# Reordered MoE weight-unit stream: small-expert output units split around the big up product, with turn, gather, selection and drain steps moved to match

A Trainium2 kernel in raw Bass, reviewed for correctness before it was run.

## The reference

~~~python
import jax, jax.numpy as jnp
from jax import lax
import numpy as np
D_MODEL = 1024
BATCH = 1
SEQ = 256
DEPTH = 2
N_A_LAYERS = DEPTH // 2
RET_HEADS = D_MODEL // 256
RET_DK = 256
RET_DV = 512
RET_CHUNK = 128
ATT_HEADS = D_MODEL // 128
ATT_HD = 128
MOBA_BLOCK = 256
MOBA_TOPK = 3
MOBA_QCHUNK = 16
D_FF = 2816
N_EXPERTS = 8
MOE_TOP_K = 2
D_FF_EXPERT = 3584
ALPHA = (2 * DEPTH) ** 0.25
BETA = (8 * DEPTH) ** -0.25
LN_EPS = 1e-5
GN_EPS = 1e-6
NEG_INF = -1e30
kernel_name = 'hybrid_retnet_moba_yoco_moe'
def layer_norm(x, g, b):
    xf = x.astype(jnp.float32)
    mu = jnp.mean(xf, -1, keepdims=True)
    var = jnp.mean(jnp.square(xf - mu), -1, keepdims=True)
    return ((xf - mu) * lax.rsqrt(var + LN_EPS) * g + b).astype(x.dtype)
def swiglu(x, w_in, w_out):
    gate, up = jnp.split(x @ w_in, 2, axis=-1)
    return (jax.nn.silu(gate) * up) @ w_out
def moe_swiglu(x, router, w_in, w_out):
    B, T, D = x.shape
    xt = x.reshape(B * T, D)
    logits = (xt @ router).astype(jnp.float32)
    top_v, top_i = lax.top_k(logits, MOE_TOP_K)
    top_w = jax.nn.softmax(top_v, axis=-1)
    gates = jnp.sum(jax.nn.one_hot(top_i, N_EXPERTS, dtype=jnp.float32) * top_w[..., None], axis=1)
    out = jnp.zeros_like(xt)
    for e in range(N_EXPERTS):
        out = out + gates[:, e:e + 1].astype(x.dtype) * swiglu(xt, w_in[e], w_out[e])
    return out.reshape(B, T, D)
def retention(x, w_in, gn_g, gn_b, w_out):
    B, T, _ = x.shape
    H, DK, DV, C = RET_HEADS, RET_DK, RET_DV, RET_CHUNK
    n = T // C
    q, k, v, g = jnp.split(x @ w_in, [H * DK, 2 * H * DK, 2 * H * DK + H * DV], axis=-1)
    def to_chunks(t, d):
        return t.astype(jnp.float32).reshape(B, n, C, H, d).transpose(1, 0, 3, 2, 4)
    qc = to_chunks(q, DK)
    kc = to_chunks(k * DK ** -0.5, DK)
    vc = to_chunks(v, DV)
    lg = jnp.log1p(-jnp.exp2(-5.0 - jnp.arange(H, dtype=jnp.float32)))
    i = jnp.arange(C)
    rel = i[:, None] - i[None, :]
    inner_decay = jnp.where(rel >= 0, jnp.exp(jnp.maximum(rel, 0) * lg[:, None, None]), 0.0)
    q_decay = jnp.exp((i + 1) * lg[:, None])[..., None]
    k_decay = jnp.exp((C - 1 - i) * lg[:, None])[..., None]
    chunk_decay = jnp.exp(C * lg)[:, None, None]
    def step(state, inp):
        qi, ki, vi = inp
        att = jnp.einsum('bhid,bhjd->bhij', qi, ki) * inner_decay
        y = (jnp.einsum('bhij,bhjv->bhiv', att, vi)
             + jnp.einsum('bhid,bhdv->bhiv', qi * q_decay, state))
        state = state * chunk_decay + jnp.einsum('bhjd,bhjv->bhdv', ki * k_decay, vi)
        return state, y
    s0 = jnp.zeros((B, H, DK, DV), jnp.float32)
    _, ys = lax.scan(step, s0, (qc, kc, vc))
    y = ys.transpose(1, 0, 3, 2, 4).reshape(B, T, H, DV)
    mu = jnp.mean(y, -1, keepdims=True)
    var = jnp.mean(jnp.square(y - mu), -1, keepdims=True)
    yn = ((y - mu) * lax.rsqrt(var + GN_EPS)).reshape(B, T, H * DV) * gn_g + gn_b
    return (jax.nn.silu(g) * yn.astype(x.dtype)) @ w_out
def shared_kv(h, kv_w):
    B, T, _ = h.shape
    k, v = jnp.split(h @ kv_w, 2, axis=-1)
    nb = -(-T // MOBA_BLOCK)
    pad = nb * MOBA_BLOCK - T
    def to_heads(t):
        t = t.reshape(B, T, ATT_HEADS, ATT_HD).transpose(0, 2, 1, 3)
        return jnp.pad(t, ((0, 0), (0, 0), (0, pad), (0, 0)))
    kp, vp = to_heads(k), to_heads(v)
    k_mean = kp.reshape(B, ATT_HEADS, nb, MOBA_BLOCK, ATT_HD).mean(axis=3)
    return kp, vp, k_mean
def moba_attention(x, w_q, w_out, kp, vp, k_mean):
    B, T, _ = x.shape
    H, HD, BL = ATT_HEADS, ATT_HD, MOBA_BLOCK
    nb = k_mean.shape[2]
    ks = min(MOBA_TOPK, nb)
    scale = HD ** -0.5
    slopes = jnp.exp2(-8.0 / H * (jnp.arange(H, dtype=jnp.float32) + 1.0))
    q = (x @ w_q).reshape(B, T, H, HD).transpose(0, 2, 1, 3)
    gate = jnp.einsum('bhtd,bhnd->bhtn', q, k_mean).astype(jnp.float32)
    qblk = jnp.arange(T) // BL
    past = jnp.arange(nb)[None, :] < qblk[:, None]
    _, sel = lax.top_k(jnp.where(past, gate, NEG_INF), ks)
    kb = kp.reshape(B, H, nb, BL, HD)
    vb = vp.reshape(B, H, nb, BL, HD)
    gather = jax.vmap(jax.vmap(lambda blocks, ix: blocks[ix]))
    offs = jnp.arange(BL)
    def attend(c):
        t0 = c * MOBA_QCHUNK
        blk = t0 // BL
        tq = t0 + jnp.arange(MOBA_QCHUNK)
        qc = lax.dynamic_slice_in_dim(q, t0, MOBA_QCHUNK, axis=2)
        ic = lax.dynamic_slice_in_dim(sel, t0, MOBA_QCHUNK, axis=2)
        kg, vg = gather(kb, ic), gather(vb, ic)
        sg = jnp.einsum('bhqd,bhqnkd->bhqnk', qc, kg).astype(jnp.float32) * scale
        kpos = ic[..., None] * BL + offs
        dist_g = (tq[None, None, :, None, None] - kpos).astype(jnp.float32)
        sg = sg - slopes[None, :, None, None, None] * dist_g
        sg = jnp.where((ic < blk)[..., None], sg, NEG_INF)
        ko = lax.dynamic_slice_in_dim(kp, blk * BL, BL, axis=2)
        vo = lax.dynamic_slice_in_dim(vp, blk * BL, BL, axis=2)
        so = jnp.einsum('bhqd,bhkd->bhqk', qc, ko).astype(jnp.float32) * scale
        opos = blk * BL + offs
        dist_o = (tq[:, None] - opos[None, :]).astype(jnp.float32)
        so = so - slopes[None, :, None, None] * dist_o[None, None]
        so = jnp.where((opos[None, :] <= tq[:, None])[None, None], so, NEG_INF)
        s_all = jnp.concatenate([sg.reshape(B, H, MOBA_QCHUNK, ks * BL), so], axis=-1)
        p = jax.nn.softmax(s_all, axis=-1).astype(vp.dtype)
        pg = p[..., :ks * BL].reshape(B, H, MOBA_QCHUNK, ks, BL)
        po = p[..., ks * BL:]
        return (jnp.einsum('bhqnk,bhqnkd->bhqd', pg, vg)
                + jnp.einsum('bhqk,bhkd->bhqd', po, vo))
    outs = lax.map(attend, jnp.arange(T // MOBA_QCHUNK))
    o = outs.transpose(1, 0, 3, 2, 4).reshape(B, T, H * HD)
    return o @ w_out
def setup_inputs(seed: int = 0) -> dict:
    key = jax.random.key(seed)
    ks = jax.random.split(key, 16)
    D = D_MODEL
    n_a = N_A_LAYERS
    n_b = DEPTH - n_a
    n_dense = (DEPTH + 1) // 2
    n_moe = DEPTH // 2
    qk_w = RET_HEADS * RET_DK
    v_w = RET_HEADS * RET_DV
    def nrm(k, shape, scale):
        return jax.random.normal(k, shape, jnp.float32) * scale
    x = nrm(ks[0], (BATCH, SEQ, D), 1.0)
    ln_g = 1.0 + nrm(ks[1], (DEPTH, 2, D), 0.02)
    ln_b = nrm(ks[2], (DEPTH, 2, D), 0.02)
    col_scale = jnp.concatenate([jnp.ones((2 * qk_w,), jnp.float32),
                                 jnp.full((v_w,), BETA, jnp.float32),
                                 jnp.ones((v_w,), jnp.float32)])
    ret_w_in = nrm(ks[3], (n_a, D, 2 * qk_w + 2 * v_w), D ** -0.5) * col_scale
    ret_gn_g = 1.0 + nrm(ks[4], (n_a, v_w), 0.02)
    ret_gn_b = nrm(ks[5], (n_a, v_w), 0.02)
    ret_w_out = nrm(ks[6], (n_a, v_w, D), BETA * v_w ** -0.5)
    kv_scale = jnp.concatenate([jnp.ones((D,), jnp.float32), jnp.full((D,), BETA, jnp.float32)])
    kv_w = nrm(ks[7], (D, 2 * ATT_HEADS * ATT_HD), D ** -0.5) * kv_scale
    moba_w_q = nrm(ks[8], (n_b, D, ATT_HEADS * ATT_HD), D ** -0.5)
    moba_w_out = nrm(ks[9], (n_b, ATT_HEADS * ATT_HD, D), BETA * D ** -0.5)
    ffn_w_in = nrm(ks[10], (n_dense, D, 2 * D_FF), D ** -0.5)
    ffn_w_out = nrm(ks[11], (n_dense, D_FF, D), BETA * D_FF ** -0.5)
    moe_router = nrm(ks[12], (n_moe, D, N_EXPERTS), D ** -0.5)
    moe_w_in = nrm(ks[13], (n_moe, N_EXPERTS, D, 2 * D_FF_EXPERT), D ** -0.5)
    moe_w_out = nrm(ks[14], (n_moe, N_EXPERTS, D_FF_EXPERT, D), BETA * D_FF_EXPERT ** -0.5)
    return {'x': x, 'ln_g': ln_g, 'ln_b': ln_b,
            'ret_w_in': ret_w_in, 'ret_gn_g': ret_gn_g, 'ret_gn_b': ret_gn_b, 'ret_w_out': ret_w_out,
            'kv_w': kv_w, 'moba_w_q': moba_w_q, 'moba_w_out': moba_w_out,
            'ffn_w_in': ffn_w_in, 'ffn_w_out': ffn_w_out,
            'moe_router': moe_router, 'moe_w_in': moe_w_in, 'moe_w_out': moe_w_out}
def reference(x, ln_g, ln_b, ret_w_in, ret_gn_g, ret_gn_b, ret_w_out, kv_w, moba_w_q, moba_w_out,
              ffn_w_in, ffn_w_out, moe_router, moe_w_in, moe_w_out):
    h = x
    kp = vp = k_mean = None
    for layer in range(DEPTH):
        if layer < N_A_LAYERS:
            mix = retention(h, ret_w_in[layer], ret_gn_g[layer], ret_gn_b[layer], ret_w_out[layer])
        else:
            j = layer - N_A_LAYERS
            mix = moba_attention(h, moba_w_q[j], moba_w_out[j], kp, vp, k_mean)
        h = layer_norm(ALPHA * h + mix, ln_g[layer, 0], ln_b[layer, 0])
        if layer % 2 == 0:
            f = swiglu(h, ffn_w_in[layer // 2], ffn_w_out[layer // 2])
        else:
            f = moe_swiglu(h, moe_router[layer // 2], moe_w_in[layer // 2], moe_w_out[layer // 2])
        h = layer_norm(ALPHA * h + f, ln_g[layer, 1], ln_b[layer, 1])
        if layer == N_A_LAYERS - 1:
            kp, vp, k_mean = shared_kv(h, kv_w)
    return h
_drawn_inputs = setup_inputs
def setup_inputs(seed=0):
    import zlib
    import numpy as np
    out = dict(_drawn_inputs(seed))
    spreads = {}
    factors = {'ret_gn_g': 7.605, 'ret_gn_b': 8.0}
    for name, (base, spread) in spreads.items():
        noise = np.random.default_rng([zlib.crc32(name.encode()), seed]).standard_normal(out[name].shape)
        drawn = base * np.exp(spread * noise) if base else spread * noise
        out[name] = __import__('jax').numpy.asarray(drawn.astype(out[name].dtype))
    for name, factor in factors.items():
        out[name] = (out[name] * factor).astype(out[name].dtype)
    return out
~~~

## The kernel before

This version passed the check below.

Parts that the change does not touch are left out, as marked.

~~~python
import math
from contextlib import ExitStack
import concourse.bass as bass
import concourse.mybir as mybir
ALU = mybir.AluOpType
ACT = mybir.ActivationFunctionType
AX = mybir.AxisListType
F32 = mybir.dt.float32
F32R = mybir.dt.float32r
U32 = mybir.dt.uint32
I32 = mybir.dt.int32
P = 128
BANK = 512
RAW = 6
SPLIT = 3
AHEAD = 3
UNIT = 2048
PIECES = 4
WARM = (10, 12)
ROUTER_WARM = (12, 3, 6, 3)
ALIGN = 512
LN_EPS, GN_EPS = 1e-5, 1e-6
NEVER = 3e38
def build(nc, x, ln_g, ln_b, ret_w_in, ret_gn_g, ret_gn_b, ret_w_out, kv_w, moba_w_q, moba_w_out,
          ffn_w_in, ffn_w_out, moe_router, moe_w_in, moe_w_out, out):
    _, SEQ, D = x.shape
    T = SEQ // P
    KD = D // P
    DEPTH = ln_g.shape[0]
    ALPHA = (2 * DEPTH) ** 0.25
    RH = D // 256
    VW = ret_w_out.shape[1]
    DV = VW // RH
    RIN = ret_w_in.shape[2]
    AH = D // P
    FF = ffn_w_out.shape[1]
    FB = 256
    NFB = FF // FB
    EX = moe_router.shape[2]
    EFF = moe_w_out.shape[2]
    NEB = EFF // BANK
    assert T == 2 and KD == 8 and DV == BANK and NFB % 2 == 1 and EX == 8
    U_RET_IN = 0
    U_RET_OUT = U_RET_IN + RIN // BANK * 2
    U_FFN = U_RET_OUT + VW // P // 2
    U_KVQ = U_FFN + 3 * NFB
    U_ATT_OUT = U_KVQ + 3 * D // BANK * 2
    U_MOE = U_ATT_OUT + KD // 2
    MRAW = 8
    MSPLIT = 4
    JOB_UNITS = 42
    JOBS = EX
    W = 2 * BANK
    BLOCK_UNITS = [4, 4, 4, 2]
    BIG_STREAM = [(part, b, q) for part, b in (("gate", 0), ("up", 0), ("gate", 1), ("out", 0), ("up", 1), ("gate", 2),
                                               ("out", 1), ("up", 2), ("gate", 3), ("up", 3), ("out", 2), ("out", 3))
                  for q in range(BLOCK_UNITS[b])]
    assert EFF == 3 * W + BANK and len(BIG_STREAM) == JOB_UNITS and U_MOE % SPLIT == 0 and JOB_UNITS % RAW == 0
    HALF = P // 2
    POSITION = [0, 4, 1, 5, 2, 6, 3, 7]
    FIRST_SMALL = 4
    SMALL = [position >= FIRST_SMALL for position in POSITION]
    BIGS, SMALLS = SMALL.count(False), SMALL.count(True)
    FIRST_KEY = 1 << 14
    assert not SMALL[0] and SMALL[-1]
    BIG_SILU = {3: (0, 0), 4: (0, 1), 11: (1, 0), 12: (1, 1), 23: (2, 0), 24: (2, 1), 33: (3, 0)}
    BIG_MUL = {7: (0, 0), 8: (0, 1), 19: (1, 0), 20: (1, 1), 31: (2, 0), 32: (2, 1), 35: (3, 0)}
    BIG_TURN = {8: (0, 0), 10: (0, 1), 20: (1, 0), 22: (1, 1), 32: (2, 0), 34: (2, 1), 37: (3, 0)}
    BIG_LO = {9: (0, 0), 11: (0, 1), 21: (1, 0), 23: (1, 1), 33: (2, 0), 35: (2, 1), 38: (3, 0)}
    def units_of(j, part, b):
        return [(j, part, b, q) for q in range(BLOCK_UNITS[b])]
    LAST = len(BLOCK_UNITS) - 1
    STREAM, START = [], {}
    for pair in range(JOBS // 2):
        for b in range(LAST + 1):
            big, small = 2 * pair, 2 * pair + 1
            end = pair == JOBS // 2 - 1 and b == LAST
            START[big, b] = len(STREAM)
            small_out = units_of(small, "out", b - 1) if b else units_of(small - 2, "out", LAST) if pair else []
            STREAM += units_of(big, "gate", b) + small_out[:2 if end else None] + units_of(big, "up", b)
            START[small, b] = len(STREAM)
            if b < LAST:
                STREAM += units_of(small, "gate", b) + units_of(big, "out", b) + units_of(small, "up", b)
            else:
                STREAM += units_of(small, "gate", b) + units_of(small, "up", b) + units_of(big, "out", b)
            if end:
                STREAM += small_out[2:] + units_of(small, "out", b)
    END = {(j, part, b): n for n, (j, part, b, q) in enumerate(STREAM)}
    assert len(STREAM) == len(set(STREAM)) == JOBS * JOB_UNITS
    BIG_BLOCKS = [(j, b) for j in range(0, JOBS, 2) for b in range(LAST + 1)]
    SMALL_BLOCKS = [(j + 1, b) for j, b in BIG_BLOCKS]
    BIG_HALVES = [(j, b, half) for j, b in BIG_BLOCKS for half in range(BLOCK_UNITS[b] // 2)]
    SILU_AT = {END[j, "gate", b] + half: (j, b, half) for j, b, half in BIG_HALVES}
    MUL_AT = {END[j, "up", b] + half: (j, b, half) for j, b, half in BIG_HALVES}
    TURN_AT = {END[j, "up", b] + 1 + 2 * half: (j, b, half) for j, b, half in BIG_HALVES}
    LO_AT = {END[j, "up", b] + 2 + 2 * half: (j, b, half) for j, b, half in BIG_HALVES}
    GATE_AT = {END[j, "gate", b]: (j, b) for j, b in SMALL_BLOCKS}
    GATE_TURN_AT = {END[j, "gate", b] + 2: (j, b) for j, b in SMALL_BLOCKS}
    UP_AT = {END[j, "up", b]: (j, b) for j, b in SMALL_BLOCKS}
    UP_TURN_AT = {END[j, "up", b] + 1: (j, b) for j, b in SMALL_BLOCKS}
    SMALL_MUL_AT = {END[j, "up", b] + 2: (j, b) for j, b in SMALL_BLOCKS}
    SMALL_HI_AT = {END[j, "up", b] + 2: (j, b) for j, b in SMALL_BLOCKS}
    SMALL_LO_AT = {END[j, "up", b] + 3: (j, b) for j, b in SMALL_BLOCKS}
    GATHER_AT = {START[j, b] + i: (pair, k) for pair in range(1, JOBS // 2)
                 for k, (j, b, i) in enumerate([(2 * pair - 2, 1, 5), (2 * pair - 2, 1, 7), (2 * pair - 2, 1, 9),
                                                (2 * pair - 1, 1, 5), (2 * pair - 1, 1, 7), (2 * pair - 1, 1, 9),
                                                (2 * pair - 2, 2, 5), (2 * pair - 2, 2, 7)])}
    SEL_AT = {START[j - j % 2, 2] + 1 + 3 * (j % 2): j for j in range(JOBS)}
    Y_AT = {END[j, "out", LAST] + j % 2: j for j in range(JOBS - 1)}
    SCATTER_AT = {END[j, "out", LAST] + (4 + 4 * t if SMALL[j] else 3 + 3 * t): (j, t) for j in range(JOBS - 2) for t in range(T)}
    SCATTER_AT.update({END[JOBS - 2, "out", LAST] + 3 + t: (JOBS - 2, t) for t in range(T)})
    ADD_AT = {n + 1: jt for n, jt in SCATTER_AT.items()}
    FIRST_GATHER = 5
    assert len(GATHER_AT) == KD * (JOBS // 2 - 1) and max(ADD_AT) == len(STREAM) and max(SMALL_LO_AT) < len(STREAM)
    QK_DRAINED = 4 + RH
    DR_XT = [0, QK_DRAINED + RH, QK_DRAINED + RH + 4, QK_DRAINED + RH + 14]
    FILLED_XT = [0, 4, 8, 12]
    ret_in = ret_w_in.rearrange("a (k p) n -> p (a k) n", p=P)
    ret_out = ret_w_out.rearrange("a (k p) n -> p (a k) n", p=P)
    kv_in = kv_w.rearrange("(k p) n -> p k n", p=P)
    q_in = moba_w_q.rearrange("a (k p) n -> p (a k) n", p=P)
    att_out = moba_w_out.rearrange("a (k p) n -> p (a k) n", p=P)
    ffn_in = ffn_w_in.rearrange("a (k p) n -> p (a k) n", p=P)
    ffn_out = ffn_w_out.rearrange("a (k p) n -> p (a k) n", p=P)
    moe_in = moe_w_in.rearrange("a e (k p) n -> p (a e k) n", p=P)
    moe_out = moe_w_out.rearrange("a e (k p) n -> p (a e k) n", p=P)
    router_in = moe_router.rearrange("a (k p) n -> p (a k) n", p=P)
    x_rows = x.rearrange("b (t p) d -> p (b t) d", p=P)
    out_rows = out.rearrange("b (t p) d -> p (b t) d", p=P)
    KVQ_DRAINED = DR_XT[2] + 4
    LAST_SUM = [U_FFN - 1, U_KVQ - 1, U_MOE - 1]
    IN_SLOTS = 24
    QK_UNITS = 8
    ctx = ExitStack()
    with ctx:
        def sem(name):
            return ctx.enter_context(nc.semaphore(name))
        map_at = [(nc.sbuf_base + 31) // 32 * 32]
        def place(name, shape, dt=F32, at=None):
            size = (math.prod(shape[1:]) * 4 + 31) // 32 * 32
            line = ALIGN if size >= ALIGN else 32
            start = (map_at[0] + line - 1) // line * line if at is None else at
            assert start + size <= nc.sbuf_usable_end, name
            if at is None:
                map_at[0] = start + size
            return nc.alloc_sbuf_tensor_at(name, shape, dt, offset=start), start
        raw, _ = place("raw", [P, RAW, UNIT])
        whi, _ = place("whi", [P, SPLIT, UNIT], F32R)
        wlo, _ = place("wlo", [P, SPLIT, UNIT], F32R)
        h, _ = place("h", [P, T, D])
        xT_hi, xT_at = place("xT_hi", [P, KD, SEQ], F32R)
        xT_lo, _ = place("xT_lo", [P, KD, SEQ], F32R)
        xT, _ = place("xT", [P, KD, SEQ], at=xT_at)
        ident, _ = place("ident", [P, P])
        eps, _ = place("eps", [P, 2])
        row_sum, _ = place("row_sum", [P, T])
        neg_mean, _ = place("neg_mean", [P, T])
        square_sum, _ = place("square_sum", [P, T])
        std, _ = place("std", [P, T])
        spare, _ = place("spare", [P, 1])
        rstd, _ = place("rstd", [P, T])
        router, _ = place("router", [P, KD, EX])
        iota_expert, _ = place("iota_expert", [P, EX])
        area = map_at[0]
        qkT, _ = place("qkT", [P, 2 * KD, SEQ])
        zT_hi, zT_at = place("zT_hi", [P, VW // P, SEQ], F32R)
        vals, vals_at = place("vals", [P, RH, T, DV])
        zT_lo, _ = place("zT_lo", [P, VW // P, SEQ], F32R, at=vals_at)
        gated, _ = place("gated", [P, RH, T, DV])
        decay, _ = place("decay", [P, RH, SEQ])
        attT, _ = place("attT", [P, 2, 3 * P])
        gn, _ = place("gn", [P, 2, 2, DV])
        normed, _ = place("normed", [P, T, DV])
        gstats, _ = place("gstats", [P, T, 6])
        gmv, _ = place("gmv", [P, T, 2])
        gstd, _ = place("gstd", [P, T])
        grstd, _ = place("grstd", [P, T])
        map_at[0] = area
        ln_gb, ln_gb_at = place("ln_gb", [P, 2, D])
        ones, _ = place("ones", [P, P])
        before, _ = place("before", [P, P])
        iota_slot, _ = place("iota_slot", [P, P])
        iota_twice, _ = place("iota_twice", [P, 2, HALF])
        merge, _ = place("merge", [P, HALF])
        key_low, _ = place("key_low", [P, EX])
        capacity, _ = place("capacity", [P, EX])
        key_limit, _ = place("key_limit", [P, EX])
        past, past_at = place("past", [P, T, SEQ])
        assert map_at[0] <= zT_at
        shared = map_at[0]
        centred, _ = place("centred", [P, T, D], at=shared)
        act2, _ = place("act2", [P, 2 * FB])
        hid2, _ = place("hid2", [P, 2 * FB])
        fT_hi, _ = place("fT_hi", [P, 2, 2, SEQ], F32R)
        fT_lo, _ = place("fT_lo", [P, 2, 2, SEQ], F32R)
        att_v, _ = place("att_v", [P, D // BANK, T, BANK])
        kqT, _ = place("kqT", [P, 2 * KD, SEQ])
        prob, _ = place("prob", [P, T, AH, SEQ])
        pT, _ = place("pT", [P, 2, 3 * P])
        neg_max, _ = place("neg_max", [P, T, AH])
        psum_p, _ = place("psum_p", [P, T, AH])
        inv_p, _ = place("inv_p", [P, T, AH])
        map_at[0] = shared
        h_hi, _ = place("h_hi", [P, T, D], F32R)
        h_lo, _ = place("h_lo", [P, T, D], F32R)
        xg_big = [place(f"xg_big{i}", [P, KD, 2, P], F32R, at=xT_at + i * 8192)[0] for i in range(2)]
        y_hi = [place(f"y_hi{i}", [P, D], F32R, at=xT_at + i * 8192)[0] for i in range(2)]
        y_lo = [place(f"y_lo{i}", [P, D], F32R, at=xT_at + i * 8192 + 4096)[0] for i in range(2)]
        ln_last, _ = place("ln_last", [P, 2, D], at=xT_at)
        whi_more, _ = place("whi_more", [P, UNIT], F32R, at=ln_gb_at)
        xg_again, _ = place("xg_again", [P, KD, 2, P], F32R, at=ln_gb_at)
        wlo_more, _ = place("wlo_more", [P, UNIT], F32R)
        xg_small = [place(f"xg_small{i}", [P, KD, P], F32R)[0] for i in range(2)]
        act4, act4_at = place("act4", [P, W])
        rows4, _ = place("rows4", [P, W], at=act4_at)
        act_small, _ = place("act_small", [P, BANK], at=past_at)
        gT_hi, gT_at = place("gT_hi", [P, 8, P], F32R)
        gT_last, _ = place("gT_last", [P, 8, P], F32R, at=gT_at)
        gT_lo, gT_lo_at = place("gT_lo", [P, 8, P], F32R)
        gT_small, gT_small_at = place("gT_small", [P, 8, P], F32R)
        y_hi_last, _ = place("y_hi_last", [P, D], F32R, at=gT_lo_at)
        y_lo_last, _ = place("y_lo_last", [P, D], F32R, at=gT_small_at)
        sel, _ = place("sel", [P, 2, T, 2 * P], F32R)
        selT = [place(f"selT{i}", [P, T * P], F32R)[0] for i in range(2)]
        logits, _ = place("logits", [P, T, EX])
        top, _ = place("top", [P, T, 8])
        top_i, _ = place("top_i", [P, T, 8], U32)
        top_f, _ = place("top_f", [P, 2, T])
        hot, _ = place("hot", [P, 2, T, EX])
        hot_w, _ = place("hot_w", [P, 2, T, EX])
        member, _ = place("member", [P, T, EX])
        two, _ = place("two", [P, 4, T])
        slot_expert, _ = place("slot_expert", [P, T, EX])
        gate_expert, _ = place("gate_expert", [P, T, EX])
        slot_of, _ = place("slot_of", [P, T, 2 * EX])
        gate_of, _ = place("gate_of", [P, T, 1 + EX])
        key, _ = place("key", [P, EX])
        key_sorted, _ = place("key_sorted", [P, EX])
        expert_at, _ = place("expert_at", [P, EX], U32)
        expert_f, _ = place("expert_f", [P, EX])
        is_at, _ = place("is_at", [P, EX, EX])
        by_position, _ = place("by_position", [P, T, EX, EX])
        excess, _ = place("excess", [P, EX])
        most, _ = place("most", [P, 1])
        over, _ = place("over", [P, 1], I32)
        more_raw, _ = place("more_raw", [P, MRAW - RAW, UNIT])
        ps = ctx.enter_context(nc.psum_tensor("ps", [P, 8, BANK], F32))
        landed = [sem(f"landed{i}") for i in range(MRAW)]
        first_piece = [sem(f"first_piece{i}") for i in range(PIECES - 1)]
        first_hi = sem("first_hi")
        first_lo = sem("first_lo")
        hi_done = sem("hi_done")
        lo_done = sem("lo_done")
        unit_used = sem("unit_used")
        x_landed = sem("x_landed")
        gn_landed = [sem(f"gn_landed{i}") for i in range(RH)]
        ln_landed = [sem(f"ln_landed{i}") for i in range(4)]
        router_landed = sem("router_landed")
        stored = sem("stored")
        zeroed = sem("zeroed")
        tables = sem("tables")
        rel_ready = sem("rel_ready")
        decay_exp = sem("decay_exp")
        decay_ready = sem("decay_ready")
        filled = sem("filled")
        act_drained = sem("act_drained")
        dve_drained = sem("dve_drained")
        score_done = sem("score_done")
        att_ready = sem("att_ready")
        silu_g = sem("silu_g")
        ret_y = sem("ret_y")
        gn_var = sem("gn_var")
        gn_std = sem("gn_std")
# ... lines 274 to 372 left out
        MOE_UNITS = JOBS * JOB_UNITS
        U_AGAIN = U_MOE + MOE_UNITS
# ... lines 375 to 380 left out
        def landings(slot, n):
            dense = len([u for u in range(U_MOE) if u % RAW == slot])
            return dense + len([i for i in range(n) if moe_slot(i) == slot])
        def moe_split(n):
            s = n % MSPLIT
# ... lines 386 to 390 left out
        def moe_source(part, b, q, e):
            if part == "out":
                return moe_out[:, bass.ds(e * (EFF // P) + 8 * b + 2 * q, 2), :], 2
            col = (part == "up") * EFF + b * W
            if b < 3:
                return moe_in[:, bass.ds(e * KD + 2 * q, 2), bass.ds(col, W)], 2
# ... lines 397 to 413 left out
        GATHERS = gathers(JOBS // 2)
        BIG_COPIES = KD * (JOBS // 2 - 1)
        block = ctx.enter_context(nc.Block())
        @block.sync
        def _(sp):
# ... lines 419 to 453 left out
            for pair in range(AH // 2):
                for i, w in enumerate((kv_in, q_in)):
                    load_unit(sp, U_KVQ + 2 + 2 * pair + i, 0, w[:, 0:KD, pair * FB:(pair + 1) * FB], KD)
            value_units(10, 1)
# ... lines 458 to 465 left out
            experts = {0: 0}
            for n, (j, part, b, q) in enumerate(STREAM):
                if n == RAW:
                    sp.wait_ge(h_ready, T * 2 + 1)
# ... lines 470 to 491 left out
        def _(pool):
            def load_gn(head):
                cols = slice(head * DV, (head + 1) * DV)
                for n, w in enumerate((ret_gn_g, ret_gn_b)):
                    pool.dma_start(gn[:, head % 2, n, :], w[0:1, cols].partition_broadcast(P)
                                   ).then_inc(gn_landed[head], 16)
            def load_ln(n):
                for k, w in enumerate((ln_g, ln_b)):
                    pool.dma_start((ln_last if n == 3 else ln_gb)[:, k, :], w[n // 2:n // 2 + 1, n % 2, :].partition_broadcast(P)
                                   ).then_inc(ln_landed[n], 16)
# ... lines 502 to 553 left out
            for n in (1, 2):
                pool.wait_ge(h_ready, T * n)
                load_ln(n)
            def select(q, t, small, position):
                if small:
                    dst, table = sel[:, q % 2, t, P:2 * P], iota_twice[:, :, :].rearrange("p a n -> p (a n)")
                else:
                    dst, table = sel[:, q % 2, t, 0:P], iota_slot[:, :]
                pool.tensor_scalar(dst, table, slot_of[:, t, position:position + 1], None,
                                   ALU.is_equal).then_inc(sel_ready, 1)
            pool.wait_ge(slots_ready, 1)
            for pair in range(1, JOBS // 2):
                if pair >= 2:
                    pool.wait_ge(selT_done, 2 * pair - 2)
                for t in range(T):
                    for j in (2 * pair, 2 * pair + 1):
                        select(pair, t, SMALL[j], POSITION[j])
            pool.wait_ge(unit_used, U_MOE + END[JOBS - 2, "up", 1] + 1)
            load_ln(3)
        @block.scalar
        def _(act):
# ... lines 575 to 666 left out
            def drain_fT(b, buf=0):
                if b is None:
                    act.wait_ge(fT_done, 1)
                    nc.scalar.activation(fT_hi[:, buf], bank(2, 2), ACT.Copy).then_inc(fT_hi_done, 1)
# ... lines 671 to 674 left out
            def ffn_pair(r, first=False, last=False):
                for half in range(2):
                    u, b = U_FFN + 2 + 3 * half, 2 * r + half + 1
                    split_hi(act, u + AHEAD, r)
                    drain_fT(None if first and half == 0 else b - 1)
                    unit_done(act, u, r)
                    nc.scalar.activation(act2[:, :], ps[:, 6 * (1 - half), :], ACT.Silu).then_inc(f_silu, 1)
# ... lines 682 to 778 left out
            def big_drains(n):
                if n in SILU_AT:
                    j, b, half = SILU_AT[n]
                    moe_unit_done(END[j, "gate", b])
                    if blocks(j, b) > 1:
                        act.wait_ge(up_turned, blocks(j, b) - 1)
                    silu_gate(half)
                if n in TURN_AT:
                    j, b, half = TURN_AT[n]
                    act.wait_ge(big_turned, 7 * (j // 2) + 2 * b + half + 1)
                    hidden_hi(half, turn_bank(j, b, half))
            def small_drains(n):
                if n in GATE_TURN_AT:
                    j, b = GATE_TURN_AT[n]
                    w = BLOCK_UNITS[b] * P
                    act.wait_ge(gate_turned, blocks(j, b))
                    if blocks(j, b) > 1:
                        act.wait_ge(small_lo, blocks(j, b) - 1)
                    nc.scalar.activation(act_small[:, 0:w], ps[:, 0, 0:w], ACT.Silu).then_inc(small_silu, 1)
                if n in SMALL_HI_AT:
                    j, b = SMALL_HI_AT[n]
                    c = 2 * BLOCK_UNITS[b]
                    moe_unit_done(n)
# ... lines 802 to 827 left out
            for n in range(MOE_UNITS):
# ... lines 829 to 831 left out
                small_drains(n)
                if n in SEL_AT:
                    copy_selT(SEL_AT[n], 3)
                if n in (1, 5):
                    if n == 1:
# ... lines 837 to 877 left out
        def _(dve):
# ... lines 879 to 894 left out
            def drain_columns(u, dst, at, scale):
                unit_done(dve, u, 0)
                nc.vector.tensor_scalar(dst, bank(at, 2), scale, None, ALU.mult).then_inc(dve_drained, 1)
            def norm_mean(n, t):
                if n < 3:
# ... lines 900 to 903 left out
                    then(nc.vector.scalar_tensor_tensor(out=h[:, t, :], in0=h[:, t, :], scalar=ALPHA,
                                                        in1=ps[:, 2 + 2 * t:4 + 2 * t, :].rearrange("p b n -> p (b n)"),
                                                        op0=ALU.mult, op1=ALU.add, accum_out=row_sum[:, t:t + 1]))
                nc.vector.tensor_scalar(neg_mean[:, t:t + 1], row_sum[:, t:t + 1], -1.0 / D, None,
                                        ALU.mult).then_inc(ln_mean, 1)
                dve.wait_ge(ln_mean, T * n + t + 1)
# ... lines 910 to 1006 left out
            def drain_fT(b, buf=0):
                if b is None:
                    dve.wait_ge(fT_hi_done, 1)
                    lo_of(fT_lo[:, buf], bank(2, 2), fT_hi[:, buf]).then_inc(fT_lo_done, 1)
# ... lines 1011 to 1014 left out
            def ffn_pair(r, first=False, last=False):
                for half in range(2):
                    u, b = U_FFN + 2 + 3 * half, 2 * r + half + 1
                    split_lo(dve, u + AHEAD, r)
                    drain_fT(None if first and half == 0 else b - 1)
                    unit_done(dve, u + 1, r)
                    dve.wait_ge(f_silu, b + 1)
# ... lines 1022 to 1057 left out
            def probabilities(pair):
                dve.wait_ge(p_exp, 2 * T * (pair + 1))
                then(nc.vector.reciprocal(inv_p[:, :, 2 * pair:2 * pair + 2], psum_p[:, :, 2 * pair:2 * pair + 2]))
                for t in range(T):
                    for head in (2 * pair, 2 * pair + 1):
                        p = prob[:, t, head, 0:P * (t + 1)]
                        ins = nc.vector.tensor_scalar(p, p, inv_p[:, t, head:head + 1], None, ALU.mult)
                ins.then_inc(p_ready, 1)
            def copy_pT(head):
# ... lines 1067 to 1109 left out
            def experts_of(t):
# ... lines 1111 to 1114 left out
                for k in range(2):
                    ins = nc.vector.tensor_scalar(hot[:, k, t, :], iota_expert[:, :], top_f[:, k, t:t + 1], None,
                                                  ALU.is_equal)
                then(ins)
# ... lines 1119 to 1136 left out
            for t in range(T):
                slots(t)
                nc.vector.tensor_scalar(sel[:, 0, t, 0:P], iota_slot[:, :], slot_expert[:, t, 0:1], None,
                                        ALU.is_equal).then_inc(sel_first, 1)
            for g in (1, 3):
# ... lines 1142 to 1169 left out
            def see_excess():
                then(nc.vector.tensor_tensor(excess[:, :], key_sorted[:, :], key_limit[:, :], ALU.subtract))
                then(nc.vector.tensor_reduce(most[:, :], excess[:, :], AX.X, ALU.max))
                nc.vector.tensor_scalar(over[:, :], most[:, :], 0.0, None, ALU.is_ge).then_inc(over_ready, 1)
            def weigh_experts():
                dve.wait_ge(gap_exp, 1)
                then(nc.vector.tensor_scalar(two[:, 2, :], two[:, 1, :], 1.0, None, ALU.add))
                then(nc.vector.reciprocal(two[:, 2, :], two[:, 2, :]))
                then(nc.vector.tensor_tensor(two[:, 3, :], two[:, 1, :], two[:, 2, :], ALU.mult))
# ... lines 1179 to 1181 left out
            def place_gates():
                then(to_positions(gate_of[:, :, 1:1 + EX], gate_expert))
                then(nc.vector.tensor_copy(gate_of[:, :, 0:1], gate_of[:, :, 1 + POSITION[-1]:2 + POSITION[-1]]))
            def add_scattered(scatters, t, gate, row_sums=None, at=6):
                dve.wait_ge(scattered, scatters + t + 1)
                nc.vector.scalar_tensor_tensor(out=h[:, t, :], in0=ps[:, at:at + 2, :].rearrange("p b n -> p (b n)"),
                                               scalar=gate, in1=h[:, t, :],
                                               op0=ALU.mult, op1=ALU.add, accum_out=row_sums).then_inc(summed, 1)
            def hidden_lo(half, at):
# ... lines 1191 to 1194 left out
            def big_drains(n):
                if n in LO_AT:
                    j, b, half = LO_AT[n]
                    dve.wait_ge(big_hi, 7 * (j // 2) + 2 * b + half + 1)
                    hidden_lo(half, turn_bank(j, b, half))
                if n in MUL_AT:
                    j, b, half = MUL_AT[n]
                    dve.wait_ge(unit_used, U_MOE + END[j, "up", b] + 1)
                    dve.wait_ge(big_silu, 7 * (j // 2) + 2 * b + half + 1)
                    times_up(half)
            def small_drains(n):
                if n in SMALL_LO_AT:
                    j, b = SMALL_LO_AT[n]
                    c = 2 * BLOCK_UNITS[b]
                    gT = gT_small_of(j, b)
                    dve.wait_ge(small_hi, blocks(j, b))
                    lo_of(gT[:, 0:c, HALF:P], act_small[:, 0:c * HALF].rearrange("p (c n) -> p c n", c=c),
                          gT[:, 0:c, 0:HALF]).then_inc(small_lo, 1)
                if n in SMALL_MUL_AT:
                    j, b = SMALL_MUL_AT[n]
                    w = BLOCK_UNITS[b] * P
                    dve.wait_ge(small_silu, blocks(j, b))
# ... lines 1217 to 1224 left out
            for n in range(MOE_UNITS + 1):
# ... lines 1226 to 1229 left out
                elif n == 2:
                    for t in range(T):
                        nc.vector.tensor_scalar(sel[:, 0, t, P:2 * P], iota_twice[:, :, :].rearrange("p a n -> p (a n)"),
                                                slot_of[:, t, POSITION[1]:POSITION[1] + 1], None,
                                                ALU.is_equal).then_inc(sel_second, 1)
                elif n == START[0, 1] + 4:
                    weigh_experts()
                elif n == START[0, 1] + 6:
                    place_gates()
                elif n == START[0, 2] + 4:
                    see_excess()
                if n - 1 in Y_AT:
# ... lines 1242 to 1254 left out
            with dve.If(more > 0):
                with dve.Fori(0, JOBS) as p:
# ... lines 1257 to 1259 left out
                    for t in range(T):
                        nc.vector.tensor_scalar(sel[:, 0, t, 0:P], iota_slot[:, :], slot_of[:, t, bass.ds(EX + p, 1)],
                                                None, ALU.is_equal).then_inc(sel_again, 1)
                    for i in range(AHEAD):
                        again_lo(p, i)
# ... lines 1265 to 1285 left out
        def _(pe):
# ... lines 1287 to 1356 left out
            def out_product_end(units, chunks, next_stage, chunks_ready):
                for t in range(T):
                    for u, (a_hi, a_lo) in zip(units, chunks):
                        if t == 0:
                            unit_ready(u)
                            if u == units[-1]:
                                pe.wait_ge(*chunks_ready)
                        elif u == units[-1] and len(units) > 2:
                            transposes_x(next_stage, 0)
                        elif u == units[-1]:
                            out_product_tile(u, t, a_hi, a_lo, False, False, (0,))
                            transposes_x(next_stage, 0)
                        halves = (1,) if t == 1 and u == units[-1] and len(units) == 2 else (0, 1)
                        last = out_product_tile(u, t, a_hi, a_lo, False, u == units[-1], halves)
                        if t == 1:
# ... lines 1372 to 1501 left out
            def transposes_p(head):
                pe.wait_ge(p_ready, head // 2 + 1)
                for c, piece in enumerate((prob[:, 0, head, 0:P], prob[:, 1, head, 0:P], prob[:, 1, head, P:SEQ])):
                    last = pe.transpose(ps[:, 6 + head % 2, c * P:(c + 1) * P], piece, ident[:, :])
                last.then_inc(pT_done, 1)
# ... lines 1507 to 1566 left out
            def gather_step(k, dst, chosen, w):
                for s, src in enumerate((h_hi, h_lo)):
                    for t in range(T):
                        last = pe.matmul(dst[:, s * w:(s + 1) * w], src[:, t, k * P:(k + 1) * P], chosen[:, t, 0:w],
# ... lines 1571 to 1604 left out
            def big_product(part, b, q, x, hi, lo):
# ... lines 1606 to 1612 left out
                else:
                    for k, half, col in pieces(b, q):
                        w = slice(col, col + BANK)
                        last = passes(ps[:, 2 * (part == "up") + half, :], x[:, k, 0, :], x[:, k, 1, :],
                                      hi[:, w], lo[:, w], k == 0, k == KD - 1)
                last.then_inc(unit_used, 1)
# ... lines 1619 to 1623 left out
            def big_unit(n):
                j, part, b, q = STREAM[n]
                if q == 0 and part == "gate":
                    if b == 0 and j > 0:
                        pe.wait_ge(big_copied, KD * (j // 2))
                    if blocks(j, b) > 1:
                        pe.wait_ge(small_silu, blocks(j, b) - 1)
                        pe.wait_ge(gate_copied, 7 * (j // 2) + 2 * b)
                    if gathered_by(START[j, b]):
                        pe.wait_ge(small_copied, gathered_by(START[j, b]))
                if q == 0 and part == "up" and blocks(j, b) > 1:
                    pe.wait_ge(small_mul, blocks(j, b) - 1)
                    pe.wait_ge(up_copied, 7 * (j // 2) + 2 * b)
# ... lines 1637 to 1644 left out
            def big_turn(n):
                if n in TURN_AT:
                    j, b, half = TURN_AT[n]
                    pe.wait_ge(big_mul, 7 * (j // 2) + 2 * b + half + 1)
                    hidden_turn(half, turn_bank(j, b, half))
# ... lines 1650 to 1652 left out
            def small_unit(n):
                j, part, b, q = STREAM[n]
                hi, lo = moe_split(n)
                if q == 0 and part == "gate":
                    pe.wait_ge(big_silu, halves(j, b))
                    if b == 0:
                        pe.wait_ge(small_copied, gathers(j // 2 + 1) if j > 1 else 2)
                    elif gathered_by(START[j, b]):
                        pe.wait_ge(small_copied, gathered_by(START[j, b]))
                if q == 0 and part == "up":
                    if b == LAST:
                        pe.wait_ge(big_mul, halves(j, b))
# ... lines 1665 to 1677 left out
                else:
                    for k, half, col in pieces(b, q):
                        last = both(ps[:, 2 * (part == "up") + half, :], xg_small[j // 2 % 2][:, k, :],
                                    hi[:, col:col + BANK], lo[:, col:col + BANK], k == 0, k == KD - 1)
                last.then_inc(unit_used, 1)
# ... lines 1683 to 1687 left out
            def small_turn(n):
                if n in GATE_TURN_AT:
                    j, b = GATE_TURN_AT[n]
                    pe.wait_ge(gate_copied, halves(j, b))
                    turn_merged(rows4, 0, 2 * BLOCK_UNITS[b]).then_inc(gate_turned, 1)
# ... lines 1693 to 1707 left out
            for n in range(MOE_UNITS):
                if n < 4:
                    pe.wait_ge((first_act, first_dve)[n % 2], n // 2 + 1)
                if n == 4:
                    pe.wait_ge(experts_sorted, 1)
                if SMALL[STREAM[n][0]]:
                    small_unit(n)
                else:
# ... lines 1716 to 1720 left out
                if n in SCATTER_AT:
# ... lines 1722 to 1726 left out
                    scatter(t, selT[j % 2], y_hi[j // 2 % 2], y_lo[j // 2 % 2], scatter_bank(j, t))
                if n in SEL_AT:
                    j = SEL_AT[n]
                    if SMALL[j]:
                        pe.wait_ge(selT_ready, j)
# ... lines 1732 to 1738 left out
            with pe.If(more > 0):
                with pe.Fori(0, JOBS) as p:
# ... lines 1741 to 1749 left out
                    turn_sel(sel[:, 0, :, 0:P], 7)
                    big = BIGS + p
                    for i in range(JOB_UNITS):
                        part, b, q = BIG_STREAM[i]
                        if q == 0 and part == "gate":
                            pe.wait_ge(big_silu, 7 * big + 2 * b)
                        if q == 0 and part == "up":
                            pe.wait_ge(big_mul, 7 * big + 2 * b)
                        if part == "out" and q % 2 == 0:
                            pe.wait_ge(big_lo, 7 * big + 2 * b + q // 2 + 1)
                        pe.wait_ge(lo_done, U_AGAIN + i + 1 + JOB_UNITS * p)
                        big_product(part, b, q, xg_again, whi[:, i % SPLIT, :], wlo[:, i % SPLIT, :])
                        if i in BIG_TURN:
                            b, half = BIG_TURN[i]
                            pe.wait_ge(big_mul, 7 * big + 2 * b + half + 1)
                            pe.wait_ge(big_lo, 7 * big + 2 * b + half)
                            hidden_turn(half, 6)
            jobs = JOBS * more
# ... lines 1768 to 1771 left out
_INS = ['x', 'ln_g', 'ln_b', 'ret_w_in', 'ret_gn_g', 'ret_gn_b', 'ret_w_out', 'kv_w', 'moba_w_q', 'moba_w_out',
        'ffn_w_in', 'ffn_w_out', 'moe_router', 'moe_w_in', 'moe_w_out']
def kernel(**inputs):
# ... lines 1775 to 1779 left out
    for name in _INS:
        a = np.ascontiguousarray(inputs[name])
        arrays[f"in_{name}"] = a
        args.append(nc.dram_tensor(f"in_{name}", a.shape, mybir.dt.from_np(a.dtype), kind="ExternalInput").ap())
    args.append(nc.dram_tensor("out_h", inputs["x"].shape, F32, kind="ExternalOutput").ap())
# ... lines 1785 to 1788 left out
~~~

## The change

The change rebalances the paired-expert MoE stream. In the wide blocks, half of the previous small-expert output units run before the big "up" units and half after, so that independent TensorE work covers the drains of both gate and up. In the last block all of these units follow the up units, except in the final pair, where half are kept for the tail. The transposes, hidden-state drains, gathers and selection transposes move to fit the new gaps, and the small expert's gate turn, multiply and hi/lo drains each happen one unit earlier.

~~~diff
--- before.py
+++ after.py
@@ -76,37 +76,40 @@
             big, small = 2 * pair, 2 * pair + 1
             end = pair == JOBS // 2 - 1 and b == LAST
             START[big, b] = len(STREAM)
             small_out = units_of(small, "out", b - 1) if b else units_of(small - 2, "out", LAST) if pair else []
-            STREAM += units_of(big, "gate", b) + small_out[:2 if end else None] + units_of(big, "up", b)
-            START[small, b] = len(STREAM)
+            mid = len(small_out) // 2
             if b < LAST:
+                STREAM += units_of(big, "gate", b) + small_out[:mid] + units_of(big, "up", b) + small_out[mid:]
+                START[small, b] = len(STREAM)
                 STREAM += units_of(small, "gate", b) + units_of(big, "out", b) + units_of(small, "up", b)
             else:
+                STREAM += units_of(big, "gate", b) + units_of(big, "up", b) + small_out[:mid if end else None]
+                START[small, b] = len(STREAM)
                 STREAM += units_of(small, "gate", b) + units_of(small, "up", b) + units_of(big, "out", b)
             if end:
-                STREAM += small_out[2:] + units_of(small, "out", b)
+                STREAM += small_out[mid:] + units_of(small, "out", b)
     END = {(j, part, b): n for n, (j, part, b, q) in enumerate(STREAM)}
     assert len(STREAM) == len(set(STREAM)) == JOBS * JOB_UNITS
     BIG_BLOCKS = [(j, b) for j in range(0, JOBS, 2) for b in range(LAST + 1)]
     SMALL_BLOCKS = [(j + 1, b) for j, b in BIG_BLOCKS]
     BIG_HALVES = [(j, b, half) for j, b in BIG_BLOCKS for half in range(BLOCK_UNITS[b] // 2)]
     SILU_AT = {END[j, "gate", b] + half: (j, b, half) for j, b, half in BIG_HALVES}
     MUL_AT = {END[j, "up", b] + half: (j, b, half) for j, b, half in BIG_HALVES}
-    TURN_AT = {END[j, "up", b] + 1 + 2 * half: (j, b, half) for j, b, half in BIG_HALVES}
-    LO_AT = {END[j, "up", b] + 2 + 2 * half: (j, b, half) for j, b, half in BIG_HALVES}
+    TURN_AT = {END[j, "up", b] + 2 + half: (j, b, half) for j, b, half in BIG_HALVES}
+    LO_AT = {END[j, "up", b] + 3 + half: (j, b, half) for j, b, half in BIG_HALVES}
     GATE_AT = {END[j, "gate", b]: (j, b) for j, b in SMALL_BLOCKS}
-    GATE_TURN_AT = {END[j, "gate", b] + 2: (j, b) for j, b in SMALL_BLOCKS}
+    GATE_TURN_AT = {END[j, "gate", b] + 1: (j, b) for j, b in SMALL_BLOCKS}
     UP_AT = {END[j, "up", b]: (j, b) for j, b in SMALL_BLOCKS}
     UP_TURN_AT = {END[j, "up", b] + 1: (j, b) for j, b in SMALL_BLOCKS}
-    SMALL_MUL_AT = {END[j, "up", b] + 2: (j, b) for j, b in SMALL_BLOCKS}
-    SMALL_HI_AT = {END[j, "up", b] + 2: (j, b) for j, b in SMALL_BLOCKS}
-    SMALL_LO_AT = {END[j, "up", b] + 3: (j, b) for j, b in SMALL_BLOCKS}
+    SMALL_MUL_AT = {END[j, "up", b] + 1: (j, b) for j, b in SMALL_BLOCKS}
+    SMALL_HI_AT = {END[j, "up", b] + 1: (j, b) for j, b in SMALL_BLOCKS}
+    SMALL_LO_AT = {END[j, "up", b] + 2: (j, b) for j, b in SMALL_BLOCKS}
     GATHER_AT = {START[j, b] + i: (pair, k) for pair in range(1, JOBS // 2)
-                 for k, (j, b, i) in enumerate([(2 * pair - 2, 1, 5), (2 * pair - 2, 1, 7), (2 * pair - 2, 1, 9),
+                 for k, (j, b, i) in enumerate([(2 * pair - 2, 1, 6), (2 * pair - 2, 1, 8), (2 * pair - 2, 1, 9),
                                                 (2 * pair - 1, 1, 5), (2 * pair - 1, 1, 7), (2 * pair - 1, 1, 9),
-                                                (2 * pair - 2, 2, 5), (2 * pair - 2, 2, 7)])}
-    SEL_AT = {START[j - j % 2, 2] + 1 + 3 * (j % 2): j for j in range(JOBS)}
+                                                (2 * pair - 2, 2, 6), (2 * pair - 2, 2, 8)])}
+    SEL_AT = {START[j - j % 2, 2] + 1 + 2 * (j % 2): j for j in range(JOBS)}
     Y_AT = {END[j, "out", LAST] + j % 2: j for j in range(JOBS - 1)}
     SCATTER_AT = {END[j, "out", LAST] + (4 + 4 * t if SMALL[j] else 3 + 3 * t): (j, t) for j in range(JOBS - 2) for t in range(T)}
     SCATTER_AT.update({END[JOBS - 2, "out", LAST] + 3 + t: (JOBS - 2, t) for t in range(T)})
     ADD_AT = {n + 1: jt for n, jt in SCATTER_AT.items()}
~~~

## The check

The check is the build for the chip, then a run in the instruction-level simulator with its race detector on. The run must end, and the outputs must be finite and agree with the reference within bounds. The ways it can end:

A. it passes
B. a data race: two accesses to the same memory (SBUF, PSUM or DRAM) that nothing orders, a PSUM bank conflict among them
C. a semaphore race: a wait that different increments can meet, or an increment or clear that is not ordered with a wait and can change what the wait sees
D. deadlock or hang: instructions wait on each other for ever, whether the build finds the cycle, the simulator stops, or the run times out
E. NaN or inf turns up in an output or on the way
F. wrong values: finite, but they differ from the reference by more than the check allows
G. a read of memory that was never written or still holds another tile's data, or an access out of bounds
H. the build refuses the kernel: no space, an operand or instruction that the hardware rules do not allow, or a check of the builder such as low-precision accumulation
I. the chip stops the program with an error

## The review, before the run

Stream arithmetic. Pair 0 has 82 units, pairs 1 and 2 have 84 each, and the final pair has 86. That is 336 = 8·42, so the length assertion holds. `GATHER_AT` offsets (6, 8, 9), (5, 7, 9), (6, 8) stay distinct and give 24 entries. `max(ADD_AT)` is END[6,"out",3]+5 = 331+5 = 336, and `max(SMALL_LO_AT)` is 331. The build-time assertions hold.

Big path. For pair 0, block 1, the gate is 20–23, small out 24–25, up 26–29, small out 30–31 and small gate 32–35.
- Multiplies fall at 29 and 30, turns at 31 and 32, lo at 32 and 33. The big out starts at 36 and waits on `big_lo`.
- The tightest case is pair 0, block 0: up ends at 7, turns at 9 and 10, lo at 10 and 11, out at 12. No wait points ahead of its producer, so no cycle appears.

`act4`/`rows4` alias. The big turn reads `act4` no later than END[up]+3. The small gate ends at END[up]+4 or later, so a drain that waits for that unit follows the turn in PE order. In the other direction, the SiLU waits on `up_turned`. Safe.

Last block. Big up now starts two units after the block start. The previous small up turn and multiply fall on the block's first unit, and PE waits `small_mul` before writing the up banks. Safe.

Small gate. The turn one unit after the gate waits `gate_copied`. The SiLU waits `gate_turned` and the previous `small_lo`. Safe.

Selection. The small copy through bank 3 moves from START+4 to START+3, and up moves from START+8 to START+6. The guard for the up bank is not shown, which leaves some doubt.

Scatter. The small scatter moves with END[small,"out",3] to 95 and 99 in pair 1. The next small out is at 108. This looks clear.

The least trusted place is `SMALL_HI_AT`, moved from END[up]+2 to END[up]+1, in the last small block.
- The final pair's tail is small gate 326–327, small up 328–329, big out 330–331, held-back small out of block 2 at 332–333, and small out of block 3 at 334–335.
- `gT_small` still holds block 2's hidden state until unit 333, so block 3's hidden state needs another buffer. That is `gT_last`, declared `at=gT_at`, which is the memory of `gT_hi`.
- Big out units 330 and 331 read `gT_hi`. With two chunks per unit, q=0 reads chunks 0–1 and q=1 reads chunks 2–3.
- The ACT hi drain covers `c = 2 * BLOCK_UNITS[b]` = 4 chunks, 0–3, so it overlaps both units.

The visible guard before that write is `moe_unit_done(n)`, where n is the drain's own position. Before the change n was 331, so ACT waited for the last reader of `gT_hi`. Now n is 330, so ACT waits only for the q=0 unit, and unit 331 may still be reading chunks 2–3.

The other dependency does not close this. The multiply that feeds the hi drain needs `up_turned`. That turn belongs to position 330 (`UP_TURN_AT` = END+1), so PE issues it before unit 331. Splitting at iteration 330 with four slots requires only unit 330.

PE has nothing to stop at for unit 331 either: the `big_lo` wait for its half was met at q=0, and its weights were split earlier. The ACT write and the PE read of the same SBUF bytes are therefore unordered. They plausibly overlap in time, since the multiply and hi copy are short beside a multi-pass output unit.

`SMALL_LO_AT` moved to 331. It writes the other half of each chunk after `small_hi`, and that does not imply unit 331 is complete, so it has the same exposure.

Earlier small blocks do not suffer: their preceding small out has finished before the new hidden state is written. Only the last block of the last pair depends on the exact unit number. If the simulator did not report the race, the big expert's last output chunks could be computed from overwritten data. Numerics, shapes and dtypes are otherwise unchanged.

Chances: A 9%, B 82%, C 1%, D 4%, E 0.5%, F 2%, G 0.5%, H 0.5%, I 0.5%.

Forecast: B

## The result

The version failed with a data race.

~~~text
RaceCondition: Single-core race (core 0)
WRITE(gT_last_119) without proper synchronization with prior op READ(gT_hi_118) which is PE instruction #6988, but this WRITE is only synchronized with PE instructions through #6983.
Prior Instruction I-16573 :  PE Matmult out=[dt.float32@ps_set+2560:[[4096, 128], [1, 512]]] in=[dt.float32r@wlo_more_112_set+512:[[2048, 128], [1, 512]], dt.float32r@gT_hi_118_set+256:[[1024, 128], [1, 128]]] start_tensor_calc=False stop_tensor_calc=False tile_size=(128, 128) tile_position=(0, 0) 
Current Instruction I-6895 : ACT Activation wait:S[small_mul]>=16 out=[dt.float32r@gT_last_119_set:[[1024, 128], [128, 4], [1, 64]]] in=[dt.float32@act_small_117_set:[[512, 128], [1, 256]], 0, 1, 0] func=ActivationFunctionType.Copy  update:S[small_hi]++1
~~~

## The repair

A later version passed the same check. Against the failing version:

~~~diff
--- before.py
+++ after.py
@@ -212,19 +212,19 @@
         ln_last, _ = place("ln_last", [P, 2, D], at=xT_at)
         whi_more, _ = place("whi_more", [P, UNIT], F32R, at=ln_gb_at)
         xg_again, _ = place("xg_again", [P, KD, 2, P], F32R, at=ln_gb_at)
         wlo_more, _ = place("wlo_more", [P, UNIT], F32R)
         xg_small = [place(f"xg_small{i}", [P, KD, P], F32R)[0] for i in range(2)]
         act4, act4_at = place("act4", [P, W])
         rows4, _ = place("rows4", [P, W], at=act4_at)
         act_small, _ = place("act_small", [P, BANK], at=past_at)
         gT_hi, gT_at = place("gT_hi", [P, 8, P], F32R)
-        gT_last, _ = place("gT_last", [P, 8, P], F32R, at=gT_at)
+        gT_last, _ = place("gT_last", [P, 4, P], F32R, at=gT_at + 4 * P * 4)
         gT_lo, gT_lo_at = place("gT_lo", [P, 8, P], F32R)
         gT_small, gT_small_at = place("gT_small", [P, 8, P], F32R)
         y_hi_last, _ = place("y_hi_last", [P, D], F32R, at=gT_lo_at)
         y_lo_last, _ = place("y_lo_last", [P, D], F32R, at=gT_small_at)
         sel, _ = place("sel", [P, 2, T, 2 * P], F32R)
         selT = [place(f"selT{i}", [P, T * P], F32R)[0] for i in range(2)]
         logits, _ = place("logits", [P, T, EX])
         top, _ = place("top", [P, T, 8])
         top_i, _ = place("top_i", [P, T, 8], U32)
~~~

## Why

`gT_last` was not separate memory. `gT_last, _ = place("gT_last", [P, 8, P], F32R, at=gT_at)` put it on top of `gT_hi`. That is safe only if every read of the hidden state that `gT_hi` still holds in the shared bytes comes before the first write of `gT_last`. The change broke that order by moving `SMALL_HI_AT` from `END[j, "up", b] + 2` to `+ 1`.

The pairs hold 82, 84, 84 and 86 units, so the last pair starts at unit 250 and its last block at 320. The end of the stream is:

- 326–327: small gate
- 328–329: small up
- 330–331: big out
- 332–333: held-back small out of block 2
- 334–335: small out of block 3

Units 326 to 335 are the same before and after the change. In that range, the positions of the small gate turn, the multiply and the hi/lo drains differ.

In the drain, ACT calls `moe_unit_done(n)` with its own position. With `+ 2`, n was 331, the last unit of the stream that reads `gT_hi`. With `+ 1`, n is 330, and unit 331 is left out.

The message fits this count:

- `wait:S[small_mul]>=16` is the last small block, since four small jobs of four blocks give 16.
- The read is at `gT_hi_118_set+256`. At 128 elements per chunk that is chunk 2, the first chunk of output unit q=1, which is unit 331. Its weights are in `wlo_more`, which agrees with a fourth split slot, since 331 mod 4 is 3.
- The write pattern `[128, 4], [1, 64]` covers 64 columns of chunks 0 to 3. In chunk 2 it touches elements 256–319, while the read touches 256–383.

The write is ordered after PE instruction #6983 and the read is #6988. No printed line holds unit 331 back for ACT, and the tool finds nothing that orders the two. `SMALL_LO_AT` moved as well. It writes columns `HALF:P` of the same chunks after waiting on `small_hi`, which does not cover unit 331 either. The tool stopped before reporting on it.

The repair is one line: `gT_last` becomes `[P, 4, P]` at `gT_at + 4 * P * 4`. That offset is 2048 bytes, so `gT_last` now occupies chunks 4–7 of `gT_hi`.

- Block 3 has `BLOCK_UNITS[3] = 2`, which is four chunks. Its big out reads only chunks 0–3.
- Chunks 4–7 were last read by block 2's big out, units 314 and 315. Those come well before unit 330, which ACT still waits for.
- The smaller shape is enough, because the last block writes `c = 2 * BLOCK_UNITS[b]` = 4 chunks. The array ends at byte 4096, which is where `gT_hi` ends.

The overlap with the chunks that units 330 and 331 read is gone, so this is a cure and does not merely silence the check. It also covers the lo write. The earlier drain position is kept. Moving the hi drain back to `+ 2` should also restore the order (not run).

The new placement of `small_out` and the moved gathers, selection turns and big turns have no part in this fault. The repaired version keeps all of them and passes.

Two things are not settled. The omitted lines would show whether #6983 ends unit 330 or the up turn at the same position. Nothing shown tells whether the run entered the `more > 0` branch, which uses the big-path buffers again.

## On a chip

It could do harm: the Trainium skill's architecture page says the engines run independently and that unsynchronised access to the same memory is a real hazard. If ACT's copy lands before PE has loaded chunks 2–3 in unit 331, part of the last big expert's output is computed from the small expert's hidden state, and nothing shown would raise an error. Whether the timing falls that way on a chip is not shown.

## The review in hindsight

The forecast was right, and so was the place. The deciding step was to number the end of the last pair and set the new drain position against the last reader of the aliased memory: "Now n is 330, so ACT waits only for the q=0 unit, and unit 331 may still be reading chunks 2–3." The tool's read at chunk 2 and its wait on `small_mul` at 16 are that spot.

The review got there by treating `at=gT_at` as an obligation. It asked which unit last reads `gT_hi` and which wait covers that unit. It also checked the other possible orderings, the up turn, the splitting ahead and `big_lo`, and did not stop at the first weak guard.

All three rest partly on lines that are left out: the multiply's wait on `up_turned`, what the splitter waits for, and the stream's own `big_lo` wait, which is printed only for the `more > 0` branch. The review states them as facts. The message bears out the conclusion, since the write is synchronised only up to a PE instruction before the read. Nothing shown makes any step of the argument false.

## What to carry to other kernels

When a drain is moved earlier and its wait is computed from its own position, the wait moves with it. Find what else that wait was protecting, above all buffers placed on another's address, and number the last reader of those bytes against the new wait. Do this for the last trip separately, since a special tail buffer may be safe by exactly one unit. If only part of the older buffer is still live, moving the alias to the dead part can remove the conflict without giving up the earlier drain; check the last reader and the next writer of that part against the waits as well.
